# A change to a kernel

A Trainium2 kernel in Tile. Each change is traced through the code before it is run; then its result is given, and at the end why.

## The inputs

From the reference program:

~~~python
D_MODEL = 1024
BATCH = 1
SEQ = 256
DEPTH = 2
CHUNK = 64
Q_BLOCK = 128
N_MIXERS = 2
EPS = 1e-6
MLA_HEADS = 16
MLA_NOPE = 64
MLA_ROPE = 32
MLA_V = 64
MLA_Q_LORA = 384
MLA_KV_LORA = 256
MLA_IN = MLA_Q_LORA + MLA_KV_LORA + MLA_ROPE
ROPE_THETA = 10000.0
SSM_EXPAND = 2
D_INNER = SSM_EXPAND * D_MODEL
SSM_HEADDIM = 64
SSM_HEADS = D_INNER // SSM_HEADDIM
SSM_GROUPS = 4
SSM_HPG = SSM_HEADS // SSM_GROUPS
SSM_STATE = 128
SSM_CONV = 4
SSM_CHUNK = CHUNK
CONV_DIM = D_INNER + 2 * SSM_GROUPS * SSM_STATE
SSM_IN = D_INNER + CONV_DIM + SSM_HEADS
D_FF = 2816
N_EXPERTS = 8
TOP_K = 2
D_EXPERT = 2816
HEAD_DIM = 64
NSA_HEADS = 8
NSA_KV_GROUPS = 2
NSA_REP = NSA_HEADS // NSA_KV_GROUPS
CMP_LEN = 32
CMP_STRIDE = 16
CMP_HIDDEN = 128
SEL_BLOCK = 64
SEL_TOPK = 16
WINDOW = 512
MOBA_HEADS = 8
MOBA_BLOCK = 256
MOBA_TOPK = 3
NEG = -1e30
TINY = 1e-30
FORCE_BONUS = 1e4
NSA_WIDTH = NSA_HEADS * HEAD_DIM
NSA_KV_WIDTH = NSA_KV_GROUPS * HEAD_DIM
_drawn_inputs = setup_inputs
def setup_inputs(seed=0):
    out = dict(first_inputs(seed))
    for name, value in second_inputs(seed + 1).items():
        if name != "x":
            out[name + "_2"] = value
    return out
def setup_inputs(seed=0):
    import zlib
    import numpy as np
    out = dict(_drawn_inputs(seed))
    spreads = {}
    factors = {'mla_q_norm': 7.102,
     'ssm_conv_b': 4.017,
     'ssm_d': 2.676,
     'ffn1_norm_2': 8.0,
     'mix_norm_2': 8.0,
     'cmpk_pos_2': 8.0,
     'ffn2_norm_2': 8.0,
     'final_norm_2': 31.664,
     'cmpv_pos_2': 8.0}
    for name, (base, spread) in spreads.items():
        noise = np.random.default_rng([zlib.crc32(name.encode()), seed]).standard_normal(out[name].shape)
        drawn = base * np.exp(spread * noise) if base else spread * noise
        out[name] = __import__('jax').numpy.asarray(drawn.astype(out[name].dtype))
    for name, factor in factors.items():
        out[name] = (out[name] * factor).astype(out[name].dtype)
    return out
~~~

## The kernel

This version passes the check below. Parts that the changes do not touch are left out, as marked.

~~~python
from contextlib import ExitStack
import numpy as np
import concourse.bass as bass
import concourse.tile as tile
from concourse import mybir
F32 = mybir.dt.float32
F32R = mybir.dt.float32r
BF16 = mybir.dt.bfloat16
I32 = mybir.dt.int32
U32 = mybir.dt.uint32
AF = mybir.ActivationFunctionType
ALU = mybir.AluOpType
AX = mybir.AxisListType
P = 128
T = 256
D = 1024
KT = 8
FT = 22
# ... lines 19 to 22 left out
NE = 8
_OFF = {}
def _consts():
# ... lines 26 to 50 left out
    put("cvalid", np.stack([(r >= 31), np.ones(P)], 1))
# ... lines 52 to 56 left out
    ang = (np.tile(end, 2).astype(np.float32)[None, :] * inv[r % 32][:, None]).astype(np.float32)
    put("cosE", np.cos(ang.astype(np.float64)))
    put("sinE", np.sin(ang.astype(np.float64)) * sgn)
    put("half2", np.stack([r < 64, r >= 64]))
    put("crow", np.stack([r < 15, (r >= 15) & (r < 30)], 1))
    return np.concatenate(cols, 1)
_C = _consts()
class K:
    def __init__(self, tc, ins, out, ctx):
        self.tc, self.nc, self.i, self.out = tc, tc.nc, ins, out
        pool = lambda name, bufs, **k: ctx.enter_context(tc.tile_pool(name=name, bufs=bufs, **k))
        self.pc = pool("const", 1)
        self.pw = pool("w", 1)
        self.pn = pool("norm", 1)
        self.ps = pool("psum", 1, space=bass.MemoryType.PSUM)
        self.nraw, self.nhi, self.nlo, self.nslot = 5, 5, 4, 14
        self.fill = []
        self.fins = []
# ... lines 75 to 80 stand in the diff
        self.uid = 0
        self.flip = False
    def name(self, s):
        self.uid += 1
        return f"{s}_{self.uid}"
    def psum(self, tag, bufs, shape, dt):
        return self.ps.tile(list(shape), dt, tag=tag, bufs=bufs, name=self.name(tag))
    def acc(self, shape=(P, 2, T), dt=F32):
        return self.psum("acc", 2, shape, dt)
    def s(self, shape=(P, 2, T), dt=F32):
        return self.psum("s", 3, shape, dt)
    def sm(self, shape, dt=F32):
        return self.psum("sm", 2, shape, dt)
    def po(self, shape=(P, 2, T), dt=F32):
        return self.psum("po", 1, shape, dt)
    def c(self, name):
        o, n = _OFF[name]
        return self.cst[:, o : o + n]
    def raw(self):
# ... lines 100 to 102 left out
        return self.pw.tile([P, 2048], F32, tag="raw", bufs=self.nraw, name=self.name("raw"))
# ... lines 104 to 112 left out
    def split(self, src):
        nc = self.nc
        nk, shape = src.shape[1], list(src.shape[2:])
        n = int(np.prod(shape))
        hs, ls = [], []
        step = max(1, 1024 // n)
        for k0 in range(0, nk, step):
            m = min(step, nk - k0)
            hi, lo = self.parts(m * n, [m] + shape)
            i = nc.scalar.copy(hi, src[:, k0 : k0 + m])
            if self.pin:
                self.tc.keep_in_program_order(i)
            nc.vector.tensor_sub(lo, src[:, k0 : k0 + m], hi)
            hs += [hi[:, k] for k in range(m)]
            ls += [lo[:, k] for k in range(m)]
        return hs, ls
    def load(self, w, k0, nk, n0, n, raw=None):
        self.filler()
        r = self.raw()[:, : nk * n].rearrange("p (k n) -> p k n", k=nk)
        self.nc.sync.dma_start(r, w[k0 * P : (k0 + nk) * P, n0 : n0 + n].rearrange("(k p) n -> p k n", p=P))
        return r
    def wtiles(self, w, kt, n0, n, first=()):
# ... lines 135 to 141 stand in the diff
        mm = self.nc.tensor.matmul
        mm(out, whi, xhi, start=first, stop=False, skip_group_check=True)
        mm(out, whi, xlo, start=False, stop=False, skip_group_check=True)
        mm(out, wlo, xhi, start=False, stop=last, skip_group_check=True)
    def gemm(self, w, kt, n0, n, x, s=False):
        a = (self.s if s else self.acc)()
        for _ in self.gemm_steps(w, kt, n0, n, x, a):
            pass
        return a
    def gemm_steps(self, w, kt, n0, n, x, a):
        for k, hi, lo in self.wtiles(w, kt, n0, n):
            for j in range((n + P - 1) // P):
                m = min(P, n - j * P)
                c = slice(j * P, j * P + m)
                self.mm3(a[:m, j], hi[:, c], lo[:, c], x[0][k], x[1][k], k == 0 and j == 0, k == kt - 1)
            yield k
    def rstd(self, *groups, bcast=True, fold=0, gap=0):
        s = self.stats(*groups, fold=fold)
# ... lines 160 to 162 left out
    def stats(self, *groups, fold=0):
# ... lines 164 to 167 left out
        for q, (xs, d) in enumerate(groups):
# ... lines 169 to 179 left out
            self.sums(ms[:, q], sqs, q == 0)
# ... lines 181 to 190 left out
    def sums(self, ms, sqs, first):
        sqs = [sq[:, j] for sq in sqs for j in range(sq.shape[1])]
        for sq in sqs:
            for t in range(2):
                self.last = self.nc.tensor.matmul(ms[:, t : t + 1], sq[:, t * P : (t + 1) * P], self.ones[:, :1],
                                                  start=first, stop=sq is sqs[-1], skip_group_check=True)
                first = False
# ... lines 198 to 218 left out
    def spread(self, r):
        dg = self.pn.tile([P, 2, P], F32, tag="dg", bufs=2, name=self.name("dg"))
        rb = self.sm([P, T])
        for t in range(2):
            self.nc.vector.tensor_scalar_mul(dg[:, t], self.ident, r[:, t : t + 1])
            self.wide = self.nc.tensor.matmul(rb[:, t * P : (t + 1) * P], self.ones, dg[:, t], start=True, stop=True)
        return rb
    def norm(self, xs, d, g, hi, lo, shift=None, src=None, gap=0):
        nc = self.nc
        rb = self.rstd((src or xs, d), fold=1 if d == D else 2, gap=gap)
        self.norm_apply(rb, xs, range(len(xs)), g, hi, lo, shift)
    def norm_apply(self, rb, xs, ks, g, hi, lo, shift=None):
        nc = self.nc
        for k in ks:
# ... lines 233 to 235 left out
            if shift is None:
                i = nc.scalar.copy(hi[k], u)
                nc.vector.tensor_sub(lo[k], u, hi[k])
            else:
                b = shift[:, k : k + 1]
                i = nc.scalar.activation(hi[k], u, AF.Identity, bias=b)
                nc.vector.scalar_tensor_tensor(lo[k], u, b, hi[k], ALU.add, ALU.subtract)
# ... lines 243 to 245 left out
    def side_by_side(self, a, b):
        for i, (pa, pb) in enumerate(zip(a, b)):
            for j, (o, w, x, start, stop) in enumerate((pb, pa)):
                m = self.nc.tensor.matmul(o, w, x, start=start, stop=stop, skip_group_check=True)
                if i or j:
                    self.tc.keep_in_program_order(m)
    def hilo_t(self, pool, shape):
        return tuple(pool.tile(list(shape), F32R, name=self.name("hl"), tag=self.name("hl")) for _ in range(2))
# ... lines 254 to 261 left out
    def setup(self, p):
# ... lines 263 to 272 left out
        self.ones = pc.tile([P, P], F32, name="ones")
        nc.vector.memset(self.ones, 1.0)
        wu = self.po([P, P])
        for _ in range(14):
            nc.tensor.matmul(wu, self.ones, self.ones, start=True, stop=True)
# ... lines 278 to 280 left out
        nc.scalar.activation(self.cond, pt, AF.Silu)
# ... lines 282 to 286 left out
        self.xT = pc.tile([P, KT, T], F32, name="xT")
# ... lines 288 to 296 left out
        self.rows([("norm_g", v("norm_g", "a b (k p) -> (a b k) p"), 32), ("ada_b", v("ada_b"), 96)], "a")
        self.rows([("qn", v("mla_q_norm"), 3), ("kvn", v("mla_kv_norm"), 2)], "e")
        self.modc = [pc.tile([P, 48], F32, name=f"mod{l}") for l in range(2)]
        self.gs = [pc.tile([P, 2, 8], F32, name=f"gs{l}") for l in range(2)]
        return s
    def setup2(self):
# ... lines 303 to 306 left out
        raw = self.raw()
        self.rows([("ssm_norm", v("ssm_norm"), 16),
                   ("conv_b", v("ssm_conv_b"), 24), ("fin1", v("final_norm", "(k p) -> k p"), 8),
                   ("n1", v("ffn1_norm_2"), 16), ("nm", v("mix_norm_2"), 16), ("n2", v("ffn2_norm_2"), 16),
                   ("fin2", v("final_norm_2", "(k p) -> k p"), 8)], "b", nc.sync, raw[:, 0 : 128])
        self.rows([("cpk", i["cmpk_pos_2"].rearrange("l (u r) d -> (l u) (r d)", r=2), 32),
                   ("cpv", i["cmpv_pos_2"].rearrange("l (u r) d -> (l u) (r d)", r=2), 32)], "d", nc.sync, raw[:, 128 : 256])
# ... lines 314 to 323 left out
        self.rows([("conv_w", v("ssm_conv_w", "a w (k p) -> (a w k) p"), 96)], "c", nc.sync, raw[:, 256 : 384])
        self.wr = self.pc.tile([P, 8, 8], F32, name="wr")
        nc.sync.dma_start(self.wr, i["moe_w_router"][0].rearrange("(k p) e -> p k e", p=P))
    def rows(self, entries, tag, dma=None, t=None):
        nc, pc = self.nc, self.pc
        n = sum(r for _, _, r in entries)
        if t is None:
            t = self.pn.tile([P, T], F32, tag="u", bufs=3, name=f"rows{tag}")[:, :P]
# ... lines 332 to 343 left out
    def ada_first(self, b):
# ... lines 345 to 347 left out
        for k0 in (0, 4):
            r = self.raw().rearrange("p (k n) -> p k n", k=4)
            for s in range(2):
                last = nc.sync.dma_start(r[:, :, s * 256 : s * 256 + 256], w[:, k0 : k0 + 4, s, b * 256 : (b + 1) * 256])
            self.cond_mm(pr, [r[:, k] for k in range(4)], k0)
        pm = self.cond_sum(pr)
        s2 = slice(2 * b, 2 * b + 2)
# ... lines 355 to 358 left out
        return last
    def cond_mm(self, pr, rs, k0):
        for k, r in enumerate(rs, k0):
            q = 32 * (k % 4)
            self.nc.tensor.matmul(pr[q : q + 32], self.cond[:, k : k + 1].broadcast_to([P, 32]), r, start=k < 4, stop=k >= 4,
                                  skip_group_check=True)
    def cond_sum(self, pr):
        row = self.pn.tile([P, 2, T], F32, tag="sq", bufs=2, name=self.name("row")).rearrange("p a b -> p (a b)")
        self.nc.scalar.copy(row, pr)
        pm = self.po([P, 4])
# ... lines 369 to 371 left out
    def ada_steps(self, l, j, pe=False):
        nc = self.nc
        st = {}
        def step(k):
            def f():
# ... lines 377 to 382 left out
                if pe:
                    pr = self.s([P, 256])
                    for q in range(4):
                        nc.tensor.matmul(pr[32 * q : 32 * q + 32], self.cond[:, k : k + 1].broadcast_to([P, 32]),
                                         r[:, q * 256 : q * 256 + 256], start=True, stop=True, skip_group_check=True)
                    if k == 0:
                        st["a"] = self.pa.tile([P, D], F32, tag="ada", bufs=2, name=self.name("ada"))[:, :256]
                        nc.scalar.copy(st["a"], pr)
                    else:
                        nc.vector.tensor_add(st["a"], st["a"], pr)
                    return
                if k == 0:
                    st["a"] = self.pa.tile([P, D], F32, tag="ada", bufs=2, name=self.name("ada"))
                a, c = st["a"], self.cond[:, k : k + 1]
# ... lines 397 to 401 left out
        def fin():
            pm = self.sm([P, 8])
            with self.tc.issue_after(self.wide.ins):
                for q in range(8):
                    a, b = (q % 2, self.ident[:, 16 * (q - q % 2) : 16 * (q - q % 2) + 1]) if pe else (q, self.ones[:, :1])
                    nc.tensor.matmul(pm[:, q : q + 1], st["a"][:, a * P : (a + 1) * P], b, start=True, stop=True)
            m = self.mod(l, j)
# ... lines 409 to 417 left out
    def filler(self, n=1):
        for _ in range(n):
            if self.fill:
                self.fill.pop(0)()
            self.fins = [(k - 1, f) for k, f in self.fins]
            if self.lag and self.fins and self.fins[0][0] < -self.lag and len(self.fins) != self.held:
                self.fins.pop(0)[1]()
    def fin(self):
        k, f = self.fins.pop(0)
# ... lines 427 to 431 left out
    def mod(self, l, j):
        return self.modc[l][:, j * 8 : (j + 1) * 8]
    def xtiles(self):
        return [self.xT[:, k] for k in range(KT)]
    def xpairs(self):
        return [self.xT[:, k : k + 2] for k in range(0, KT, 2)]
# ... lines 438 to 440 left out
    def xlate(self, g, first=None, p=None):
        nc = self.nc
        h = self.h2
        if first is not None:
            gg = self.p2.tile([P, KT], F32, tag="gg", bufs=1, name="gg")
            nc.vector.tensor_mul(gg, g, first)
            g = gg
        for k, x in enumerate(self.xtiles()):
# ... lines 449 to 451 left out
        if first is None:
# ... lines 453 to 455 left out
        for j, x in enumerate(self.xpairs()):
# ... lines 457 to 460 left out
            for b in range(2):
                k = 2 * j + b
                nc.scalar.activation(o[:, b], x[:, b], AF.Square, scale=first[:, k : k + 1])
# ... lines 464 to 470 left out
        self.sums(ms[:, 0], self.fold([self.part, self.square(self.xpairs()[3])], 1), True)
        self.sums(ms[:, 1], self.fold(sqs, 1), False)
# ... lines 473 to 481 left out
        def update():
            r1 = self.spread(y1)
            for k, x in enumerate(self.xtiles()):
                nc.vector.scalar_tensor_tensor(x, x, first[:, k : k + 1], r1, ALU.mult, ALU.mult)
        return h, rb, update
    def resid(self, a, n0, g, last=True):
        for j in range(2):
            k = n0 // P + j
            x = self.xT[:, k]
            self.nc.vector.scalar_tensor_tensor(x, a[:, j], g[:, k : k + 1], x, ALU.mult, ALU.add)
        if last:
            self.resid_sq(n0)
# ... lines 494 to 501 left out
    def swiglu(self, g, shift, wg, wu, wd, out, late=False, first=None):
        nc = self.nc
        with ExitStack() as c:
            p = c.enter_context(self.tc.tile_pool(name=self.name("ff"), bufs=1, reuse_waits="tile"))
            if late:
                h, rb, update = self.xlate(g, first, p)
                rb = rb[:, None, :].broadcast_to([P, 2, T])
            else:
                self.frx, self.frxn = p, 2
                h = self.xnorm(self.hilo(p, KT), g, shift, 2)
# ... lines 512 to 514 left out
            for j in range(11):
                if not late:
                    self.filler(j % 2)
                a = self.gemm(wg, KT, j * 256, 256, h)
                b = self.gemm(wu, KT, j * 256, 256, h, s=True)
                s = p.tile([P, 2, T], F32, tag="s", bufs=2, name=self.name("s"))
                if late:
                    i = nc.vector.tensor_mul(s, a, rb)
                    if first is not None and j == 2:
                        with self.tc.issue_after(i.ins):
                            update()
                    nc.scalar.activation(s, s, AF.Silu)
                    nc.vector.tensor_mul(s, s, rb)
                else:
                    nc.scalar.activation(s, a, AF.Silu)
# ... lines 530 to 570 left out
    def mla(self):
        nc, i = self.nc, self.i
        v, mm = nc.vector, nc.tensor.matmul
        self.nslot, self.wpe, self.npe = 4, 384, 3
        with ExitStack() as c:
# ... lines 576 to 585 left out
            h = self.hilo_s(p, KT)
            w = i["mla_w_in"][0]
            ra = kTa.rearrange("p (k a) t -> p k (a t)", k=KT)
            rc = vs.rearrange("p a b c -> p (a b c)")[:, : KT * 192].rearrange("p (k n) -> p k n", k=KT)
            parts, a = {}, []
            def block(b):
                if not a:
                    a.extend([self.acc(), self.acc(), self.s()])
                self.norm_apply(rb, self.xtiles(), (2 * b, 2 * b + 1), self.gs[0][:, 0], h[0], h[1], self.mod(0, 0))
                ks = (2 * b, 2 * b + 1)
                for k, u in [(k, u) for k in ks for u in range(3)] if b < 3 else [(k, u) for u in range(3) for k in ks]:
                        hi, lo = ((parts[b][q][k % 2][:, u * 256 : u * 256 + 256] if u < 2 else parts["c", k // 4][q][k % 4])
                                  for q in range(2))
                        for j in range(2):
                            m = 64 if u == 2 and j == 1 else P
                            s = slice(j * P, j * P + m)
                            self.mm3(a[u][:m, j], hi[:, s], lo[:, s], h[0][k], h[1][k], k == 0 and j == 0, k == 7)
# ... lines 603 to 611 left out
            parts[0], parts["c", 0] = self.split(ra[:, 0:2]), self.split(rc[:, 0:4])
# ... lines 613 to 615 left out
            parts[1] = self.split(ra[:, 2:4])
            wa(2)
            last = self.ada_first(3)
            block(1)
            parts[2], parts["c", 1] = self.split(ra[:, 4:6]), self.split(rc[:, 4:8])
            block(2)
            with self.tc.issue_after(last.ins):
                wa(3)
            parts[3] = self.split(ra[:, 6:8])
            block(3)
            self.fillers([self.ada_steps(0, j, True) for j in (2, 3, 4)])
            with self.tc.issue_after(last.ins):
                self.filler(4)
            def keys_w(u):
                r = self.load(i["mla_w_ukv"][0], 0, 2, u * 1024, 1024)
                hi, lo = self.split(r.rearrange("p k (h s e) -> p k s h e", s=2, e=64))
                return ([t.rearrange("p s h e -> p s (h e)") for t in ts] for ts in (hi, lo))
            def keys(u, hl=None):
                hi, lo = hl or keys_w(u)
                for q in range(2):
                    a = self.acc()
                    for k in range(2):
                        for j in range(2):
                            s = slice((q * 2 + j) * P, (q * 2 + j + 1) * P)
                            self.mm3(a[:, j], hi[k][:, 0, s], lo[k][:, 0, s], ckv[0][k], ckv[1][k],
                                     k == 0 and j == 0, k == 1)
                    h0 = u * 8 + q * 4
                    for b in range(2):
                        r = slice(b * 64, b * 64 + 64)
                        v.tensor_mul(kTa[:64, h0 + b : h0 + 4 : 2], a[r], rbk[r, None, :].broadcast_to([64, 2, T]))
                for t in range(2):
                    a = self.s((P, 512))
                    ts = slice(t * P, t * P + P)
                    for k in range(2):
                        mm(a, ckv[0][k][:, ts], hi[k][:, 1], start=k == 0, stop=False)
                        mm(a, ckv[0][k][:, ts], lo[k][:, 1], start=False, stop=False)
                        mm(a, ckv[1][k][:, ts], hi[k][:, 1], start=False, stop=k == 1)
                    nc.scalar.mul(vs[:, t, u * 8 : u * 8 + 8], a.rearrange("p (h e) -> p h e", e=64), rtk[:, t : t + 1])
            def queries_r(u):
                r = self.raw()[:, :1536].rearrange("p (k h e) -> p k h e", k=3, e=P)
# ... lines 656 to 661 left out
            def queries(u, hl=None):
                hi, lo = hl or self.split(queries_r(u))
                qT = p.tile([P, 4, T], F32, tag="qT", bufs=3, name=self.name("qT"))
                for q in range(2):
                    a = self.acc()
                    for k in range(3):
                        for j in range(2):
                            self.mm3(a[:, j], hi[k][:, 2 * q + j], lo[k][:, 2 * q + j], cq[0][k], cq[1][k],
# ... lines 670 to 672 left out
            k0 = keys_w(0)
            q0 = queries_r(0)
            self.pin = True
            def latent(hl, g, xs):
                h, l = hl
# ... lines 678 to 683 left out
            q0 = self.split(q0)
# ... lines 685 to 687 left out
            keys(0, k0)
# ... lines 689 to 704 left out
            kw = dict(skip_group_check=True)
# ... lines 706 to 708 left out
            for g in range(4):
# ... lines 710 to 712 left out
                if g == 0:
                    with self.tc.issue_after(last.ins):
                        self.setup2()
                po = self.po()
                for hp in range(2):
# ... lines 718 to 720 left out
                    for hh in (2 * hp, 2 * hp + 1):
# ... lines 722 to 729 left out
                        o = po[(hh % 2) * 64 : (hh % 2) * 64 + 64, hp]
                        av.append([(o, vs[:, 0, hd], pt[:, :T], True, False), (o[:, P:], vs[:, 1, hd], pt[:, T:], False, True)])
                    self.side_by_side(*av)
                s2 = slice(2 * (g % 2), 2 * (g % 2) + 2)
                oh, ol = (ot[b][g // 2][:, s2] for b in range(2))
                nc.scalar.copy(oh, po)
                v.tensor_sub(ol, po, oh)
            for n0 in range(0, D, 256):
                a = self.gemm(i["mla_w_out"][0], KT, n0, 256, oT)
                self.resid(a, n0, self.mod(0, 2))
            self.frx = None
    def softmax(self, p, s, segs, scale, gates=None):
# ... lines 742 to 746 left out
        st = p.tile([P, 3, n], F32, tag=f"st{n}", bufs=4, name=self.name("st"))
        for j, (a, b) in enumerate(segs[:2]):
            v.tensor_reduce(st[:, 0, j : j + 1], s[:, a:b], AX.X, ALU.max)
        if n == 4:
            v.tensor_reduce(st[:, 0, 2:4], s[:, segs[2][0] : e].rearrange("p (a b) -> p a b", a=2), AX.X, ALU.max)
        v.tensor_scalar_mul(st[:, 1], st[:, 0], -scale)
# ... lines 753 to 755 left out
        for j, (a, b) in enumerate(segs):
            nc.scalar.activation(pe[:, a:b], s[:, a:b], AF.Exp, bias=st[:, 1, j : j + 1], scale=scale,
                                 accum_out=st[:, 2, j : j + 1])
        if gates is not None:
            v.tensor_scalar_max(st[:, 2], st[:, 2], TINY)
        v.reciprocal(st[:, 0], st[:, 2])
        if gates is not None:
            v.tensor_mul(st[:, 0], st[:, 0], gates)
        for j, (a, b) in enumerate(segs):
            v.tensor_scalar_mul(pe[:, a:b], pe[:, a:b], st[:, 0, j : j + 1])
# ... lines 766 to 772 left out
    def mamba(self):
# ... lines 774 to 777 left out
        with ExitStack() as c:
            p = c.enter_context(self.tc.tile_pool(name="ssm", bufs=1))
            h = self.xnorm(self.hilo_s(p, KT), self.gs[1][:, 0], self.mod(1, 0), 0)
# ... lines 781 to 783 left out
            def conv(n0, out):
                a = self.gemm(w, KT, D * 2 + n0, 256, h, s=n0 == 2560)
                k0 = n0 // P
                for j in range(2):
                    k = k0 + j
# ... lines 789 to 793 left out
                nc.scalar.activation(out, out, AF.Silu)
# ... lines 795 to 797 left out
            r = self.load(w, 0, 8, 5120, 32)
            hi, lo = self.split(r)
            pf = self.sm([32, T])
            for k in range(8):
                self.mm3(pf, hi[k], lo[k], h[0][k], h[1][k], k == 0, k == 7)
# ... lines 803 to 863 left out
            for g in range(4):
                xs.append(self.slot(p))
                zz.append(self.slot(p))
                for j in range(2):
                    s2 = slice(2 * j, 2 * j + 2)
                    conv(g * 512 + j * 256, xs[g][:, s2])
                    if g < 3:
                        nc.scalar.activation(zz[g][:, s2], self.gemm(w, KT, g * 512 + j * 256, 256, h), AF.Silu)
# ... lines 872 to 883 left out
            def heads(g, xd):
                for j in range(4):
                    if j % 2 == 0:
                        py = self.po()
                    for b in range(2):
                        hd = g * 8 + 2 * j + b
                        pe = self.s([P, 3, P])
                        mm(pe, sel[:, hd : hd + 1].broadcast_to([96, P]), r3, start=True, stop=False, skip_group_check=True)
                        mm(pe[:, 0], idb, msl, start=False, stop=True, skip_group_check=True)
                        mm(pe[:, 2], idb, msl, start=False, stop=True, skip_group_check=True)
# ... lines 894 to 905 left out
            def norm(g):
                v.tensor_mul(xs[g], xs[g], zz[g])
                t = [self.slot(p, F32R) for _ in range(2)]
                yl = [[s[:, k] for k in range(4)] for s in t]
                for b in range(2):
                    y[b].extend(yl[b])
                self.norm([xs[g][:, j] for j in range(4)], 512, self.cols["ssm_norm"][:, g * 4 : g * 4 + 4], *yl,
                          src=[xs[g][:, j : j + 2] for j in (0, 2)])
            xd = tokens(0)
            for g in range(5):
# ... lines 916 to 922 left out
                if g == 0:
                    for j in range(2):
                        nc.scalar.copy(zz[3][:, 2 * j : 2 * j + 2], self.gemm(w, KT, 1536 + j * 256, 256, h))
                if g == 3:
                    nc.scalar.activation(zz[3], zz[3], AF.Silu)
# ... lines 928 to 940 left out
            self.hf = self.raw().rearrange("p (k t) -> p k t", k=KT)
            for n in range(4):
                self.resid(acc[n] if n < 3 else self.gemm(wo, 16, 768, 256, y), n * 256, self.mod(1, 2))
                self.route_x(2 * n)
    def route_shift(self):
        ps = self.sm([P, 8])
        shift = self.mod(1, 3)
        for k in range(KT):
# ... lines 949 to 955 left out
    def moe(self):
        nc, i, tc = self.nc, self.i, self.tc
        v, mm = nc.vector, nc.tensor.matmul
        wg, wu, wd = i["moe_w_gate"][0], i["moe_w_up"][0], i["moe_w_down"][0]
        with ExitStack() as c:
            p = c.enter_context(tc.tile_pool(name="moe", bufs=1, reuse_waits="tile"))
            self.more, self.nload = p, -1
            first = [self.load(w[0], k0, 4, 0, 512) for w in (wg, wu) for k0 in (0, 4)]
            ht = self.hilo_t(p, (P, 2, D))
            rt = p.tile([P, 12, 2, 8], F32, name="rt")
            lg, mx, ixf, oh, gates, pos, tmp = (rt[:, j] for j in range(7))
            with tc.tile_pool(name="moe_r", bufs=1) as q:
# ... lines 968 to 971 left out
                def logits(ks):
                    for k in ks:
                        for t in range(2):
                            mm(pl[:, t], hf[:, k, t * P : (t + 1) * P], wr[:, k], start=k == 0 and t == 0, stop=k == 7,
                               skip_group_check=True)
                logits(range(6))
                ms = self.stats((self.xpairs(), D), fold=1)
                with tc.issue_after(self.last.ins):
# ... lines 980 to 985 left out
                ones, tris = (q.tile([P, P], BF16, name=self.name("rb")) for _ in range(2))
                v.tensor_copy(ones, self.ones)
# ... lines 988 to 1004 left out
                mm(pp[:, 0], tris, sel[:, 0], start=True, stop=False, skip_group_check=True)
                mm(pp[:, 1], ones, sel[:, 0], start=False, stop=False, skip_group_check=True)
                mm(pp[:, 1], tris, sel[:, 1], start=False, stop=False, skip_group_check=True)
                mm(pp[:, 2], ones, sel[:, 0], start=False, stop=False, skip_group_check=True)
                mm(pp[:, 2], ones, sel[:, 1], start=False, stop=True, skip_group_check=True)
                def rows(k2):
                    for t in range(2):
                        pt = pts[k2][t]
                        hh, hl = (a[:, t, k2 * 512 : k2 * 512 + 512] for a in ht)
                        nc.scalar.mul(hh, pt, r[:, t : t + 1])
                        pin(v.scalar_tensor_tensor(hl, pt, r[:, t : t + 1], hh, ALU.mult, ALU.subtract))
                mc = q.tile([P, 1], F32, name="mc")
                mi = p.tile([P, 1], I32, name="mi")
                pin(v.scalar_tensor_tensor(pos, sel, -1000.0, pp[:, :2], ALU.mult, ALU.add))
                g = p.tile([P, 2, 2, P], F32R, tag="g", bufs=1, name=self.name("g"))
                for b in range(2):
                    self.onehot(g[:, :, b], pos, b, 0, pin)
                rows(0)
                rows(1)
                v.tensor_reduce(mc, pp[:, 2], AX.X, ALU.max)
                v.tensor_copy(mi, mc)
                sc = q.tile([P, 4, 2], F32, name="sc")
                v.tensor_sub(sc[:, 0], mx[:, :, 1], mx[:, :, 0])
                nc.scalar.activation(sc[:, 1], sc[:, 0], AF.Exp)
                v.tensor_scalar_add(sc[:, 2], sc[:, 1], 1.0)
                v.reciprocal(sc[:, 2], sc[:, 2])
                v.tensor_mul(sc[:, 3], sc[:, 1], sc[:, 2])
                for t in range(2):
# ... lines 1033 to 1046 stand in the diff
            pin(self.nc.vector.tensor_scalar(g[:, t], self.c("iota"), base - 1000.0, pos[:, t, e : e + 1], ALU.add, ALU.is_equal))
# ... lines 1048 to 1054 stand in the diff
            nc.tensor.transpose(ps[:, t * P : (t + 1) * P], gf[:, t], self.ident)
        for t in range(2):
            mm(ps[:, T : T + 1], gf[:, t], gates[:, t, e : e + 1], start=t == 0, stop=t == 1, skip_group_check=True)
        v.tensor_copy(gt, ps[:, :T])
# ... lines 1059 to 1065 stand in the diff
        def gather(e):
            if e:
                g = p.tile([P, 2, 2, P], F32R, tag="g", bufs=1, name=self.name("g"))
# ... lines 1069 to 1076 stand in the diff
                    for b in range(2):
                        for k in range(4):
                            kk = slice((k2 + k) * P, (k2 + k + 1) * P)
                            for t in range(2):
                                mm(pxs[k // 2][:, k % 2], ht[b][:, t, kk], g[:, t], start=k % 2 == 0 and b == 0 and t == 0,
                                   stop=b == 1 and t == 1, skip_group_check=True)
                px = pxs[k2 // 2 % 2]
                for k in range(2):
                    s = self.mod(1, 3)[:, k2 + k : k2 + k + 1]
# ... lines 1086 to 1095 stand in the diff
                n = min(512, FT * P - j * 512)
                nb = n // P
                ab = []
                for w in (wg, wu):
                    a = self.acc([P, n])
                    for k, hi, lo in self.wtiles(w[e], KT, j * 512, n, first):
                        mm(a, xh[:, k], hi, start=k == 0, stop=False, skip_group_check=True)
                        mm(a, xh[:, k], lo, start=False, stop=False, skip_group_check=True)
                        mm(a, xl[:, k], hi, start=False, stop=k == 7, skip_group_check=True)
                    ab.append(a)
                s = q.tile([P, 512], F32, tag="s", bufs=2, name=self.name("s"))[:, :n]
                nc.scalar.activation(s, ab[0], AF.Silu)
                v.tensor_mul(s, s, ab[1])
                pt = self.sm([P, nb, P])
# ... lines 1110 to 1122 stand in the diff
                a = self.acc([P, n])
                for k, hi, lo in self.wtiles(wd[e], FT, n0, n):
# ... lines 1125 to 1147 stand in the diff
            g = q.tile([P, 2, P], F32, tag="g", bufs=1, name=self.name("g"))
            self.onehot(g, pos, e, P)
            gt, gr = self.rowwise(q, g, gates, e, F32)
            x = q.tile([P, KT, P], F32, tag="x", bufs=1, name=self.name("x"))
            for k4 in range(2):
                px = self.s([P, 4, P])
                for k in range(4):
                    kk = slice((k4 * 4 + k) * P, (k4 * 4 + k + 1) * P)
                    for b in range(2):
                        for t in range(2):
                            mm(px[:, k], hf[b][:, t, kk], g[:, t], start=k == 0 and b == 0 and t == 0,
                               stop=b == 1 and t == 1, skip_group_check=True)
                for k in range(4):
                    kk = k4 * 4 + k
                    v.tensor_scalar_add(x[:, kk], px[:, k], self.mod(1, 3)[:, kk : kk + 1])
            f = q.tile([P, FT, P], F32, tag="f", bufs=1, name=self.name("f"))
            for j in range(11):
                a = self.acc()
                for b, w in enumerate((wg, wu)):
                    r = load(w[e], 0, 8, j * 256)
                    for k in range(8):
                        mm(a[:, b], x[:, k], r[:, k], start=b == 0 and k == 0, stop=k == 7, skip_group_check=True)
                s = q.tile([P, T], F32, tag="s", bufs=1, name=self.name("s"))
                nc.scalar.activation(s, a[:, 0], AF.Silu)
# ... lines 1172 to 1176 left out
            for n0 in range(0, D, 256):
                a = self.acc()[:, 0]
                for k0 in range(0, FT, 8):
                    nk = min(8, FT - k0)
                    r = load(wd[e], k0, nk, n0)
                    for k in range(nk):
                        mm(a, f[:, k0 + k], r[:, k], start=k0 + k == 0, stop=k0 + k == FT - 1, skip_group_check=True)
                y = q.tile([P, 256], F32, tag="y", bufs=1, name=self.name("y"))
                v.tensor_scalar_mul(y, a, gr)
                po = self.s([P, 2, T])
                for b in range(2):
                    mm(po[:, b], y[:, b * P : (b + 1) * P], gt, start=True, stop=True, skip_group_check=True)
                self.resid(po, n0, self.mod(1, 5), False)
    def rope2(self, p, a):
# ... lines 1191 to 1194 left out
        for j in range(4):
            s, d = slice(j * 32, j * 32 + 32), slice((j ^ 1) * 32, (j ^ 1) * 32 + 32)
# ... lines 1197 to 1200 left out
    def gemm_tok(self, w, n0, x, hl=None):
        a = self.acc()
        mm = self.nc.tensor.matmul
        for k, hi, lo in self.wtiles(w, KT, n0, 256):
            for t in range(2):
                ts = slice(t * P, t * P + P)
                mm(a[:, t], x[0][k][:, ts], hi, start=k == 0 and t == 0, stop=False, skip_group_check=True)
                mm(a[:, t], x[0][k][:, ts], lo, start=False, stop=False, skip_group_check=True)
                mm(a[:, t], x[1][k][:, ts], hi, start=False, stop=k == 7, skip_group_check=True)
        return a
    def mixer(self, l):
        nc, i = self.nc, self.i
        v, mm = nc.vector, nc.tensor.matmul
# ... lines 1214 to 1216 left out
        with ExitStack() as c:
# ... lines 1218 to 1228 left out
            gw = self.slot(p, tag="oa", bufs=2).rearrange("p a b -> p (a b)")[:, : KT * 24].rearrange("p (k n) -> p k n", k=KT)
            nc.sync.dma_start(gw, w[:, 512:536].rearrange("(k p) n -> p k n", p=P))
            cw1 = []
            for nm in ("cmpk_w1_2", "cmpv_w1_2"):
                for k0 in (0, 8):
                    t = self.slot(p, tag="sgm", bufs=4).rearrange("p a b -> p (a b)").rearrange("p (k n) -> p k n", k=8)
                    nc.sync.dma_start(t, i[nm][l, k0 * P : (k0 + 8) * P].rearrange("(k p) n -> p k n", p=P))
# ... lines 1236 to 1238 left out
            a = self.gemm(w, KT, 536, 256, h)
            zb = self.slot(p, tag="ob", bufs=2).rearrange("p a b -> p (a b)")[:, :768].rearrange("p (a b c) -> p a b c", a=2, b=3)
            for g in range(2):
                for par in range(2):
                    s = slice(g * 64, g * 64 + 64)
# ... lines 1244 to 1254 left out
            def compress():
                hid = []
                for b, nm in enumerate(("cmpk_w1_2", "cmpv_w1_2")):
# ... lines 1258 to 1286 left out
            for k2 in range(2):
                r = self.load(w, k2 * 4, 4, 792, 512)
                hi, lo = self.split(r)
                hv, lv = ([t.rearrange("p (s n) -> p s n", s=4) for t in ts] for ts in (hi, lo))
                for k in range(4):
# ... lines 1292 to 1294 left out
                    for t in range(2):
                        ts = slice(t * P, t * P + P)
                        o = av[:, t].rearrange("p (s n) -> p s n", s=2)
                        mm(o, h[0][kk][:, ts], hv[k][:, 1::2], start=kk == 0 and t == 0, stop=False, skip_group_check=True)
                        mm(o, h[0][kk][:, ts], lv[k][:, 1::2], start=False, stop=False, skip_group_check=True)
                        mm(o, h[1][kk][:, ts], hv[k][:, 1::2], start=False, stop=kk == 7, skip_group_check=True)
# ... lines 1301 to 1308 left out
            hi, lo = self.split(gw)
            pg = self.sm([24, T])
            for k in range(KT):
                self.mm3(pg, hi[k], lo[k], h[0][k], h[1][k], k == 0, k == 7)
# ... lines 1313 to 1319 left out
            gt = p.tile([P, 8, 6], F32, name="gt")
            for j, b in enumerate((2, 1, 0)):
                v.tensor_copy(gt[:, :, 2 * j : 2 * j + 2], gv[:, :, b])
            v.tensor_scalar_mul(gt[:, :, 4], gt[:, :, 4], self.c("cvalid")[:, 0:1])
            def heads(n0):
                t = self.slot(p, tag="qk", bufs=4)
                for j in range(2):
                    a = self.acc()
                    for _ in self.gemm_steps(w, KT, n0 + j * 256, 256, h, a):
# ... lines 1329 to 1341 left out
            def outs(po, ts, j):
                o = [t[:, j : j + 2] for t in ts]
                nc.scalar.copy(o[0], po)
                v.tensor_sub(o[1], po, o[0])
            halves = (slice(0, 64), slice(64, 128))
            two = lambda a: a.rearrange("p (a b) -> p a b", b=P)
            def scores(q, k, cmp=None):
                ss = [self.s([P, 414 if cmp else 384]) for _ in halves]
                ab = []
                for s, rr in zip(ss, halves):
# ... lines 1352 to 1356 left out
                for s in ss:
                    if cmp:
                        mm(s[:, :P], idb, mq[:, :P], start=False, stop=True, skip_group_check=True)
                        mm(s[:, T:], idb, mq, start=False, stop=True, skip_group_check=True)
                    else:
                        mm(two(s)[:, 0::2], idb, mq[:, None, :P].broadcast_to([P, 2, P]), start=False, stop=True, skip_group_check=True)
                return ss
            ob = [self.slot(p, F32R, "ob", 2) for _ in range(2)]
            for j in range(4):
                if j % 2 == 0:
                    po = self.po()
                av = []
                for b, s in enumerate(scores(qb[:, j], kb[:, j])):
                    pt = self.softmax(p, s, ((0, P), (P, 384)), scale)
                    o, vh = po[halves[b], j % 2], slice(j * P + b * 64, j * P + b * 64 + 64)
                    av.append([(o, vb[:, 0, vh], pt[:, :T], True, False), (o[:, P:], vb[:, 1, vh], pt[:, T:], False, True)])
                self.side_by_side(*av)
                if j % 2:
                    outs(po, ob, j - 1)
            oa = [self.slot(p, F32R, "oa", 2) for _ in range(2)]
            for j in range(4):
                if j % 2 == 0:
                    po = self.po()
                g = j // 2
                vh = slice(g * 64, g * 64 + 64)
                for br in (1, 0):
# ... lines 1383 to 1385 left out
                    for b, s in enumerate(ss):
                        g0 = 0 if br else 2
                        pt = self.softmax(p, s, segs, scale, gt[:, 2 * j + b, g0 : g0 + len(segs)])
                        o = po[halves[b], j % 2]
# ... lines 1390 to 1395 left out
                if j % 2:
                    outs(po, oa, j - 1)
            sgm = []
            for b in range(2):
                for j2 in range(2):
                    t = self.slot(p, tag="sgm", bufs=4)
                    for j in range(2):
                        nc.scalar.copy(t[:, 2 * j : 2 * j + 2], self.gemm(w, KT, 2840 + b * D + j2 * 512 + j * 256, 256, h))
# ... lines 1404 to 1409 left out
            for n in range(4):
                t2 = []
                for b, nm in enumerate(("w_branch_nsa_2", "w_branch_moba_2")):
# ... lines 1413 to 1420 left out
            mx = tuple([m[b][k // 4][:, k % 4] for k in range(KT)] for b in range(2))
            for n0 in range(0, D, 256):
                self.resid_c(self.gemm(i["w_out_2"][l], KT, n0, 256, mx), n0, 1.0)
    def second(self, l):
# ... lines 1425 to 1427 left out
        self.swiglu(g("n1"), None, i["ffn1_wg_2"][l], i["ffn1_wu_2"][l], i["ffn1_wd_2"][l], half, True,
# ... lines 1429 to 1431 left out
    def finish(self, g):
        nc = self.nc
        with ExitStack() as c:
# ... lines 1435 to 1437 left out
            for k in range(KT):
# ... lines 1439 to 1452 left out
def _body(tc, ins, out):
    with ExitStack() as ctx:
        k = K(tc, ins, out, ctx)
        i = ins
        with tc.tile_pool(name="ada", bufs=1) as k.pa:
# ... lines 1458 to 1460 left out
            k.swiglu(k.gs[0][:, 1], k.mod(0, 3), i["ffn_w_gate"][0], i["ffn_w_up"][0], i["ffn_w_down"][0],
                     lambda a, n0: k.resid(a, n0, k.mod(0, 5)))
# ... lines 1463 to 1465 left out
        k.h2 = k.hilo(k.p2, KT)
# ... lines 1467 to 1491 left out
~~~

## The check

Each version is built for the chip and then run in the instruction-level simulator with its race detector on. The run must end, and the outputs must be finite and agree with the reference within bounds. A version can fail by a data race, a semaphore race, a deadlock, NaN or inf, wrong values, a read of memory that it has not written, or a refusal by the build. The simulator fills memory that was never written with NaN and refuses most reads of bytes that still belong to an earlier tile. Tile gives a tile its slot at its first write; tiles of one tag take their slots in the order in which the code first writes them, while other ready work may be reordered; a deadlock over slots is found when the kernel is built.

## Change 1, to the kernel above

~~~diff
--- before.py
+++ after.py
@@ -75,6 +75,7 @@
         self.lag = 0
         self.frx, self.frxn, self.nfr = None, 1, 0
         self.more, self.nload = None, 0
+        self.pre = []
         self.part = None
         self.pin = False
         self.held = None
@@ -135,7 +136,8 @@
         k0 = 0
         while k0 < kt:
             nk = min(2048 // n, kt - k0)
-            for k, (hi, lo) in enumerate(zip(*self.split(first.pop(0) if first else self.load(w, k0, nk, n0, n)))):
+            hl = self.pre.pop(0) if self.pre else self.split(first.pop(0) if first else self.load(w, k0, nk, n0, n))
+            for k, (hi, lo) in enumerate(zip(*hl)):
                 yield k0 + k, hi, lo
             k0 += nk
     def mm3(self, out, whi, wlo, xhi, xlo, first, last):
@@ -1033,14 +1035,14 @@
                     v.tensor_scalar_mul(gates[:, t], oh[:, t], sc[:, 2, t : t + 1])
                     v.scalar_tensor_tensor(gates[:, t], tmp[:, t], sc[:, 3, t : t + 1], gates[:, t], ALU.mult, ALU.add)
             split = 4
+            st = {"g": g, "rows": [], "back": [], "load": lambda: nc.values_load(mi[0:1, 0:1], min_val=0, max_val=T)}
             with tc.tile_pool(name="moe_e", bufs=1, reuse_waits="tile") as q:
-                self.moe_main(p, q, ht, pos, gates, first, 0, split, g)
-            n = nc.values_load(mi[0:1, 0:1], min_val=0, max_val=T)
-            with tc.If(n > P):
+                self.moe_main(p, q, ht, pos, gates, first, 0, split, st)
+            with tc.If(st["n"] > P):
                 with tc.tile_pool(name="moe_o", bufs=1) as q:
                     self.moe_rest(q, ht, pos, gates)
             with tc.tile_pool(name="moe_f", bufs=1, reuse_waits="tile") as q:
-                self.moe_main(p, q, ht, pos, gates, [], split, NE)
+                self.moe_main(p, q, ht, pos, gates, [], split, NE, st)
             self.more = None
     def onehot(self, g, pos, e, base, pin=lambda i: i):
         for t in range(2):
@@ -1048,7 +1050,7 @@
     def rowwise(self, q, g, gates, e, dt):
         nc = self.nc
         v, mm = nc.vector, nc.tensor.matmul
-        gt = q.tile([P, T], dt, tag="gt", bufs=3, name=self.name("gt"))
+        gt = q.tile([P, T], dt, tag="gt", bufs=2, name=self.name("gt"))
         gf = g.bitcast(F32) if dt != F32 else g
         ps = self.po([P, 272])
         for t in range(2):
@@ -1059,7 +1061,7 @@
         gr = q.tile([P, 1], F32, tag="gr", bufs=3, name=self.name("gr"))
         v.tensor_copy(gr, ps[:, T : T + 1])
         return gt, gr
-    def moe_main(self, p, q, ht, pos, gates, first, e0, e1, g0=None):
+    def moe_main(self, p, q, ht, pos, gates, first, e0, e1, st):
         nc, i = self.nc, self.i
         v, mm = nc.vector, nc.tensor.matmul
         wg, wu, wd = i["moe_w_gate"][0], i["moe_w_up"][0], i["moe_w_down"][0]
@@ -1069,8 +1071,8 @@
                 for b in range(2):
                     self.onehot(g[:, :, b], pos, e + b, 0)
             else:
-                g = g0
-            xh, xl = (q.tile([P, KT, 2 * P], F32R, tag=s, bufs=1, name=self.name(s)) for s in ("xh", "xl"))
+                g = st["g"]
+            xh, xl = (p.tile([P, KT, 2 * P], F32R, tag=s, bufs=1, name=self.name(s)) for s in ("xh", "xl"))
             for k2 in range(0, KT, 2):
                 if k2 % 4 == 0:
                     pxs = [self.s() for _ in range(2)]
@@ -1086,10 +1088,15 @@
                     nc.scalar.activation(xh[:, k2 + k], px[:, k], AF.Identity, bias=s)
                     v.scalar_tensor_tensor(xl[:, k2 + k], px[:, k], s, xh[:, k2 + k], ALU.add, ALU.subtract)
             return g, [(xh[:, :, b * P : b * P + P], xl[:, :, b * P : b * P + P]) for b in range(2)]
-        nc.scalar.activation(q.tile([1, 1], F32, name="tab"), self.ones[:1, :1], AF.Silu)
-        g, rows = gather(e0)
-        back = []
+        if e0 == 0:
+            nc.scalar.activation(q.tile([1, 1], F32, name="tab"), self.ones[:1, :1], AF.Silu)
+            st["g"], st["rows"] = gather(e0)
+        else:
+            st["last"]()
+        g, rows, back = st["g"], st["rows"], st["back"]
         for e in range(e0, e1):
+            if e == 1:
+                st["n"] = st["load"]()
             xh, xl = rows.pop(0)
             fh, fl = [], []
             for j in range(6):
@@ -1110,13 +1117,13 @@
                 for b in range(nb):
                     nc.tensor.transpose(pt[:, b], s[:, b * P : (b + 1) * P], self.ident)
                 if rows and j == 1:
-                    back = [self.rowwise(q, g[:, :, b], gates, e + b, F32R) for b in range(2)]
+                    back = [self.rowwise(p, g[:, :, b], gates, e + b, F32R) for b in range(2)]
                 f = [q.tile([P, 4, P], F32R, tag=t, bufs=6, name=self.name(t))[:, :nb] for t in ("fh", "fl")]
                 nc.scalar.copy(f[0], pt)
                 v.tensor_sub(f[1], pt, f[0])
                 fh += [f[0][:, b] for b in range(nb)]
                 fl += [f[1][:, b] for b in range(nb)]
-            if not rows and e + 1 < e1:
+            if not rows and e + 1 < NE:
                 g, rows = gather(e + 1)
             gt, gr = back.pop(0)
             for n0, n in ((0, 512), (512, 512)) if e < NE - 1 else ((0, 512), (512, 256), (768, 256)):
@@ -1125,23 +1132,29 @@
                     mm(a, fh[k], hi, start=k == 0, stop=False, skip_group_check=True)
                     mm(a, fh[k], lo, start=False, stop=False, skip_group_check=True)
                     mm(a, fl[k], hi, start=False, stop=k == FT - 1, skip_group_check=True)
-                yh, yl = (q.tile([P, 512], F32R, tag=t, bufs=1, name=self.name(t))[:, :n] for t in ("yh", "yl"))
+                yh, yl = (p.tile([P, 512], F32R, tag=t, bufs=1, name=self.name(t))[:, :n] for t in ("yh", "yl"))
                 nc.scalar.activation(yh, a, AF.Identity, scale=gr)
                 v.scalar_tensor_tensor(yl, a, gr, yh, ALU.mult, ALU.subtract)
-                for n1 in range(0, n, 256):
-                    po = self.s([P, 2, T])
-                    for b in range(2):
-                        s = slice(n1 + b * P, n1 + (b + 1) * P)
-                        mm(po[:, b], yh[:, s], gt, start=b == 0, stop=False, skip_group_check=True)
-                        mm(po[:, b], yl[:, s], gt, start=False, stop=True, skip_group_check=True)
-                    self.resid(po, n0 + n1, self.mod(1, 5), e == NE - 1)
+                def sums(n0=n0, n=n, yh=yh, yl=yl, gt=gt, e=e):
+                    for n1 in range(0, n, 256):
+                        po = self.s([P, 2, T])
+                        for b in range(2):
+                            s = slice(n1 + b * P, n1 + (b + 1) * P)
+                            mm(po[:, b], yh[:, s], gt, start=b == 0, stop=False, skip_group_check=True)
+                            mm(po[:, b], yl[:, s], gt, start=False, stop=True, skip_group_check=True)
+                        self.resid(po, n0 + n1, self.mod(1, 5), e == NE - 1)
+                if e + 1 == e1 < NE and n0:
+                    self.pre = [self.split(self.load(wg[e1], k0, 4, 0, 512)) for k0 in (0, 4)]
+                    st.update(g=g, rows=rows, back=back, last=sums)
+                else:
+                    sums()
     def moe_rest(self, q, ht, pos, gates):
         nc, i = self.nc, self.i
         v, mm = nc.vector, nc.tensor.matmul
         wg, wu, wd = i["moe_w_gate"][0], i["moe_w_up"][0], i["moe_w_down"][0]
         hf = [a.bitcast(F32) for a in ht]
         def load(w, k0, nk, n0):
-            r = q.tile([P, 8, 256], F32, tag="raw", bufs=2, name=self.name("oraw"))[:, :nk]
+            r = q.tile([P, 8, 256], F32, tag="raw", bufs=1, name=self.name("oraw"))[:, :nk]
             nc.gpsimd.dma_start(r, w[k0 * P : (k0 + nk) * P, n0 : n0 + 256].rearrange("(k p) n -> p k n", p=P))
             return r
         for e in range(NE):
~~~

### Trace

1. Hunks in order.
 - `__init__` adds `self.pre = []`.
 - `wtiles` takes a split pair from `self.pre` before `first` or a load.
 - `moe` builds the dict `st`, passes it to both `moe_main` calls, and replaces `n` by `st["n"]`.
 - `rowwise` changes tag `gt` from 3 to 2 slots.
 - `gather` moves `xh`/`xl` from `q` to `p`.
 - The head of `moe_main` gathers only for `e0 == 0` and otherwise calls `st["last"]()`. The value load moves to `e == 1`.
 - `gt`/`gr` of the main path move to `p`, and the gather bound becomes `NE`.
 - `yh`/`yl` move to `p`. The scatter becomes `sums`, deferred once.
 - `moe_rest` takes its `raw` tag to one slot.

2. `self.pre`: who fills it and who drains it? It is filled only where `e + 1 == e1 < NE and n0`. In the first call `e1` is 4, so this holds at e=3, n0=512. In the second call `e1` is 8 and `8 < 8` is false. At e=3 the output blocks are (0,512) and (512,512), so it fires once. At that point the `wtiles` generator over `wd[3]` is exhausted, so it cannot steal an entry. The next `wtiles` call must be for `wg[4]`. Between them stand `moe_rest`, which uses its own local `load`, and `st["last"]`, which runs only matmuls and `resid(..., False)`. Neither enters `wtiles`.

3. Shapes of the prefetch. Expert 4, j=0 has n = min(512, 2816) = 512 and nk = 2048 // 512 = 4, hence two trips, k0=0 and 4. The prefetch made `self.load(wg[e1], k0, 4, 0, 512)` for 0 and 4. These are the same weight, columns and order, and both entries are popped. The `wu` call then finds `pre` empty and loads normally. `first` is `[]` in that call, and the conditional never pops it.

4. Slots of the prefetched parts. With n=512, `split` steps by 1024 // 512 = 2, so each load gives two hi and two lo tiles, four of each in all. The printed values are `self.nhi, self.nlo = 5, 4`; the body of `parts` is left out. Can holding four lo tiles across the If lock? Nothing between the prefetch and the `wg[4]` matmuls asks for a part. The first new part belongs to `wu[4]`, which follows those matmuls in program order and waits only for their reads. The raw tiles are free once split. Each split writes its slots after the `wd[3]` parts, whose readers are earlier matmuls. No circular wait follows.

5. Expert rotation by hand.
 - Call one, `gather(0)`: rows 0 and 1. e=0 pops one; at j=1 one row remains, so `back` gets experts 0 and 1.
 - e=1: rows are empty after the pop, so `gather(2)` follows the j loop. e=2 fills `back` with 2 and 3.
 - e=3: rows are empty and `3 + 1 < NE`, so `gather(4)` runs and rows hold 4 and 5. `back.pop(0)` then takes expert 3 and leaves an empty list.
 - `st.update(g=g, rows=rows, back=back, last=sums)` stores this.
 - Call two, e=4: pop leaves row 5; at j=1 `back` gets 4 and 5 from the stored `g`. e=5 gathers 6, and e=7 gathers nothing since 8 is not below 8.
 All keys are set before they are read.

6. `xh`/`xl` have one slot each in `p`. `gather(2)` overwrites them after all six j trips of expert 1, so all readers stand before it. The data of `gather(4)` is written before the If and read at e=4 and 5. `p` stays open through it all, and `moe_rest` allocates `x` in its own pool. The one slot of `g` likewise keeps the pair 4,5 until `gather(6)`, after `rowwise` at e=4.

7. Are two `gt` slots enough? At e=2, j=1, experts 2 and 3 need both slots. `gt` of 0 and 1 was last read by `sums` of e=1, already issued. The tight place is the deferred one: `gt` of expert 3 is still read by `last`. `st["last"]()` opens call two, ahead of e=4, j=1, which next writes tag `gt`. The same order serves `yh`/`yl`: expert 3, n0=512 fills the one slot, and its next writer is e=4, n0=0. In `moe_rest` each expert makes one `gt` and reads it within its trip.

8. Closure binding. `def sums(n0=n0, n=n, yh=yh, yl=yl, gt=gt, e=e)` freezes e=3, n0=512. `po`, `s` and `b` are local. `yh`, `yl` and `gt` belong to `p`, so closing `moe_e` does not free them. `gr` was consumed before deferral. The PSUM group is unchanged: the first matmul on each `po` has `start=b == 0`, and b=1 finds its columns' bits cleared by the first and overwrites, as the Trainium skill's PSUM page describes. Each `po` is allocated when `sums` executes, so it does not hold a bank over the If.

9. Result arithmetic. The deferred contribution now lands on `xT` after any overflow contribution. `moe_rest` reads `ht`, `pos`, `gates` and `mod`, and adds into `xT`; it does not consume `xT` for its inputs. Addition order changes only rounding. If the If is not taken, the deferred sum still runs, since it is outside.

10. The count register. `st["load"]` reads `mi[0:1, 0:1]`, written by `v.tensor_copy(mi, mc)` before `moe_e` opens. It is called at e=1, which only call one reaches, before `tc.If(st["n"] > P)`. No printed code rewrites `mi`. The value is live over more instructions, but no printed main-path line loads another.

11. Space. Per partition `p` gains 16384 for `xh`/`xl`, 4096 for `yh`/`yl`, 2048 for `gt` and 96 for padded `gr`: 22624 bytes.
 - Former `moe_e`, visible: 16384 + 4096 + 3072 + 96 + 32 (`tab`) + `s` 4096 + `fh`/`fl` 24576 = 52352.
 - New `moe_e` plus growth: 28704 + 22624 = 51328.
 - New `moe_o`: raw 8192, g 1024, gt 2048, gr 96, x 4096, f 11264, s 1024, y 1024 = 28768; plus 22624 = 51392. That is below 52352.
 `moe_r` is partly left out; its printed tiles are at most some hundred bytes each, so its new total stays far from this peak as far as seen.

12. One raw slot in `moe_rest`: each `r` is read by its matmuls before the next `load`, both for `wg`/`wu` and for the three `wd` chunks. No trip holds two, so the second DMA merely waits.

13. The dropped `tab` activation in call two wrote a scratch tile nobody read. The build puts table loads before activations, so values stand. New reads use engines and memories as before: TensorE reads `p` tiles in SBUF and VectorE reads one PSUM input.

14. Weighing: no fault was found. The riskiest access is the deferred read of expert 3's `yh`, `yl` and `gt` after the If. It is closed by `st["last"]()` standing before every new write of those tags. Remaining doubt lies in the left-out `parts`, `raw` and `moe_r` lines. The forecast is a pass.

Verdict before the run: it passes the check (chance of passing: 86 in 100).

### Result

The version passed the check. It also gave the right result on a Trainium2 chip.

## Why change 1 passed

A near version was refused by the build:

~~~text
ValueError: Not enough space for pool "moe_o" with 37.09375 kb per partition, max_allocated=0 in MemoryType.SB. There was 28.6875 kb per partition left
  Pool allocated at kernel.py:1042
  line 1502, in kernel: _body(tc, ins, out)
  line 1467, in _body: with ExitStack() as ctx:
~~~

From that version to this one:

~~~diff
--- before.py
+++ after.py
@@ -1051,5 +1051,5 @@
         nc = self.nc
         v, mm = nc.vector, nc.tensor.matmul
-        gt = q.tile([P, T], dt, tag="gt", bufs=3, name=self.name("gt"))
+        gt = q.tile([P, T], dt, tag="gt", bufs=2, name=self.name("gt"))
         gf = g.bitcast(F32) if dt != F32 else g
         ps = self.po([P, 272])
@@ -1155,5 +1155,5 @@
         hf = [a.bitcast(F32) for a in ht]
         def load(w, k0, nk, n0):
-            r = q.tile([P, 8, 256], F32, tag="raw", bufs=2, name=self.name("oraw"))[:, :nk]
+            r = q.tile([P, 8, 256], F32, tag="raw", bufs=1, name=self.name("oraw"))[:, :nk]
             nc.gpsimd.dma_start(r, w[k0 * P : (k0 + nk) * P, n0 : n0 + 256].rearrange("(k p) n -> p k n", p=P))
             return r
~~~

The weak place is space. Experts' data must outlive the first `moe_main` pool, so `xh`/`xl`, `yh`/`yl` and `gt` now come from `p`, and `gr` with them, since the same `rowwise` call makes it. That pool stays open while `moe_o` is allocated for the overflow branch, and it grows by 16384 + 4096 + 2048 + 96 = 22624 bytes per partition.

The near version had `bufs=3` for `gt` and `bufs=2` for `raw` in `moe_rest`. Its `moe_o` sums to 37984 bytes, exactly the message's 37.09375 kb, against 28.6875 kb left. One `raw` slot saves 8192 bytes and two `gt` slots save 1024, giving 28768 bytes (28.09375 kb). The `gt` line also shrinks the copy in `p`, so by count 29.6875 kb is left, a margin of 1632 bytes. Either edit alone would still miss by count (not run). The deciding rule, that a pool must fit in what the open pools leave, comes from the message.

The fewer slots are sound in the code. Each `rowwise` call makes one `gt` tile and the main path calls it for two experts at a time, and `st["last"]()` reads expert 3's before expert 4's `rowwise` writes. In `moe_rest` each `r` is read before the next `load`. The prefetched `self.pre` holds exactly the two splits that `wg[4]` at j=0 takes.

The trace in hindsight. The forecast was right. Steps 11 and 12 decided it: the 28768 bytes for `moe_o` match the message's 37984 less 9216. Step 11 compared with the old `moe_e` total of 52352; the message, with the 1024 bytes that the `gt` line saves in `p`, now gives the direct figure, 30400 bytes left for 28768.

Step 7 is false in a detail: "`gt` of 0 and 1 was last read by `sums` of e=1". Expert 0's tile is last read by `sums` of e=0, since each e pops its own; the conclusion stands.

Steps 4 and 11 leaned on left-out lines, `parts` and `moe_r`. The result settles both doubts for the build: no slot deadlock, and every pool fits.

To carry over. When tiles move to an outer pool so that they survive a branch, add that growth to every pool opened inside its lifetime, the rarely taken branch included, and check that each reduced `bufs` count still covers the tiles alive together.
